# A change to a kernel

A Trainium2 kernel in Tile. Each change is traced through the code before it is run; then its result is given, and at the end why.

## The inputs

From the reference program:

~~~python
D_MODEL = 1024
BATCH = 1
SEQ = 512
DEPTH = 2
GRID_W = 64
CTX_LEN = 256
N_EVEN = (DEPTH + 1) // 2
N_ODD = DEPTH // 2
N_MOD = 6
NORM_EPS = 1e-6
W_A = D_MODEL // 2
HY_ORDER = 2
HY_SHORT = 3
HY_BANDS = 16
HY_EMB = 2 * HY_BANDS + 1
HY_FFN = 64
HY_TARGET = 1e-2
HY_FAST_PCT = 0.3
HY_SLOW_PCT = 1.5
W_B = D_MODEL // 2
SGU_GROUPS = 4
SGU_DH = W_B // SGU_GROUPS
CHUNK = 128
D_RNN = ((4 * D_MODEL // 3 + 127) // 128) * 128
RG_HEADS = 16
RG_DH = D_RNN // RG_HEADS
RG_CONV = 4
RG_C = 8.0
D_FF = ((8 * D_MODEL // 3 + 255) // 256) * 256
kernel_name = 'hybrid_hyena_sgu_rglru_dit_block'
~~~

The reference program's inputs, by name, type and shape:

~~~text
x: float32 [1, 512, 1024]
c: float32 [1, 1024]
ctx: float32 [1, 256, 1024]
c_ctx: float32 [1024]
w_ada: float32 [2, 1024, 6144]
b_ada: float32 [2, 6144]
norm_mix_g: float32 [2, 1024]
norm_ffn_g: float32 [2, 1024]
w_in_even: float32 [1, 1024, 2560]
w_out_even: float32 [1, 1024, 1024]
hy_conv_w: float32 [1, 3, 1536]
hy_conv_b: float32 [1, 1536]
hy_f1_w: float32 [1, 33, 64]
hy_f1_b: float32 [1, 64]
hy_f2_w: float32 [1, 64, 64]
hy_f2_b: float32 [1, 64]
hy_f3_w: float32 [1, 64, 2048]
hy_f3_b: float32 [1, 2048]
hy_sin_freq: float32 [1, 64]
hy_skip: float32 [1, 2, 512]
sgu_ln_g: float32 [1, 512]
sgu_w: float32 [1, 4, 128, 128]
sgu_b: float32 [1, 4, 128]
w_in_odd: float32 [1, 1024, 2816]
rg_conv_w: float32 [1, 4, 1408]
rg_conv_b: float32 [1, 1408]
rg_wa: float32 [1, 2, 16, 88, 88]
rg_ba: float32 [1, 2, 1408]
rg_wx: float32 [1, 2, 16, 88, 88]
rg_bx: float32 [1, 2, 1408]
rg_lam: float32 [1, 2, 1408]
w_out_odd: float32 [1, 1408, 1024]
w_ffn_in: float32 [2, 1024, 5632]
w_ffn_out: float32 [2, 2816, 1024]
final_norm_g: float32 [1024]
~~~

## The kernel

This version passes the check below. Parts that the changes do not touch are left out, as marked.

~~~python
import math
import numpy as np
import concourse.bass as bass
import concourse.tile as tile
from concourse import mybir
from concourse.masks import make_identity
F32 = mybir.dt.float32
F32R = mybir.dt.float32r
I32 = mybir.dt.int32
AF = mybir.ActivationFunctionType
ALU = mybir.AluOpType
PSUM = bass.MemoryType.PSUM
DRAM = bass.MemoryType.DRAM
P = 128
D = 1024
KD = D // P
LX = 512
LC = 256
T = LC + LX
DFF = 2816
NPAIR = DFF // P
DR = 1408
NR = DR // P
RDH = 88
# ... lines 25 to 28 left out
BLK0 = ((0, 512), (512, T))
BLK1 = ((LC, 512), (512, T))
def segs(t0, t1):
    return [(max(a, t0), min(b, t1), v) for a, b, v in ((0, LC, 1), (LC, T, 0)) if max(a, t0) < min(b, t1)]
def cols(x, a, b):
    if not isinstance(x, tuple):
        return x[:, a:b]
    return x[0][:, a:b] if b <= LC else x[1][:, a - LC:b - LC]
# ... lines 37 to 63 left out
def constants():
# ... lines 65 to 78 left out
    for L, s in ((LX, "x"), (LC, "c")):
        th = 2 * np.pi * (np.arange(L) + 0.5) / (2 * L)
# ... lines 81 to 97 left out
def layout(i):
    a = {}
    g = {k: np.asarray(v) for k, v in i.items()}
    xt = np.concatenate([g["ctx"][0], g["x"][0]], 0).T
# ... lines 102 to 115 left out
    a["woe"] = wtiles(g["w_out_even"][0])
    a["wio"] = wtiles(g["w_in_odd"][0])
# ... lines 118 to 137 left out
def program(tc, A, out):
# ... lines 139 to 142 left out
    def op(name, side="left", **kw):
        cm = tc.tile_pool(name=name, bufs=1, side=side, **kw)
        opened.append(cm)
        return cm, cm.__enter__()
    def cl(cm):
        opened.remove(cm)
        cm.__exit__(None, None, None)
    _, cst = op("cst")
    _, wp = op("wp")
    W = {"pre": 0, "n": 0, "slots": [wp, wp, wp]}
    _, ps = op("ps", space=PSUM)
    _, dr = op("dr", space=DRAM)
    cnt = [0]
    def nm(s):
        cnt[0] += 1
        return f"{s}_{cnt[0]}"
    def mmt():
        return ps.tile([P, 2, 512], F32, tag="mm", bufs=2, name=nm("mm"))
    def smt():
        return ps.tile([P, 512], F32, tag="sm", bufs=4, name=nm("sm"))
    prm = cst.tile([P, NPC], F32, name="prm")
    nc.sync.dma_start(prm, A["prm"])
# ... lines 165 to 171 left out
    def load_w(src, n, rows=P):
        raw = wp.tile([P, 1024], F32, tag="raw", bufs=3, name=nm("raw"))
        nc.sync.dma_start(raw[:rows, :n], src)
        return raw
    def conv_w(raw, n, hi=None, lo=None, rows=P):
        if hi is None:
            p_ = W["slots"][W["n"] % len(W["slots"])]
            b_ = W["slots"].count(p_)
            W["n"] += 1
            hi = p_.tile([P, 1024], F32R, tag="whi", bufs=b_, name=nm("whi"))
            lo = p_.tile([P, 1024], F32R, tag="wlo", bufs=b_, name=nm("wlo"))
        act.copy(hi[:rows, :n], raw[:rows, :n])
        dve.tensor_sub(lo[:rows, :n], raw[:rows, :n], f(hi)[:rows, :n])
        return hi, lo
    def split_w(src, n, hi=None, lo=None, rows=P):
        with tc.high_priority(offset=W["pre"] if hi is None else 0):
            return conv_w(load_w(src, n, rows), n, hi, lo, rows)
    def split(hi, lo, src):
        act.copy(hi, src)
        dve.tensor_sub(lo, src, f(hi))
    def mm3(outs, terms):
        n = len(terms)
        for k, (wh, wl, xh, xl) in enumerate(terms):
            for pi, (w, x) in enumerate(((wh, xh), (wh, xl), (wl, xh))):
                for o, xx in zip(outs, x):
                    pe.matmul(o, w, xx, start=(k == 0 and pi == 0), stop=(k == n - 1 and pi == 2))
    def apply_w(w, ks, xhi, xlo, outs, cols):
        wh, wl = w
        mm3(outs, [(wh[:, k * P:(k + 1) * P], wl[:, k * P:(k + 1) * P],
                    [xhi[k][:, a:b] for a, b in cols], [xlo[k][:, a:b] for a, b in cols]) for k in ks])
# ... lines 202 to 216 stand in the diff
        t = pl.tile([P, n], F32, tag=tag + "t", name=nm("nt"))
        dve.tensor_scalar(v, src, scale, eps, op0=ALU.mult, op1=ALU.add)
        yi = y.bitcast(I32)
        dve.tensor_single_scalar(yi, v.bitcast(I32), 1, op=ALU.logical_shift_right)
        dve.tensor_scalar(yi, yi, -1, 0x5F3759DF, op0=ALU.mult, op1=ALU.add)
        dve.tensor_scalar_mul(v, v, -0.5)
        for _ in range(3):
            dve.tensor_mul(t, y, v)
            dve.tensor_mul(t, t, y)
            dve.scalar_tensor_tensor(y, t, 1.5, y, op0=ALU.add, op1=ALU.mult)
        return y
# ... lines 228 to 250 stand in the diff
                act.copy(sb, self.ps)
                pt = smt()
                for q in range(4):
                    pe.transpose(pt[:, P * q:P * (q + 1)], sb[:, P * q:P * (q + 1)], ident)
                m = cst.tile([P, 2, 16], F32, name=f"mod{l}{r}")
                for v in range(2):
                    dve.tensor_add(m[:, v, :].rearrange("p (j q) -> p j q", q=4),
                                   pt.rearrange("p (q j s) -> p j q s", q=4, j=4)[:, :, :, v],
                                   pc(f"b_ada{l}")[:, 16 * r:16 * r + 16].rearrange("p (j q) -> p j q", q=4))
                mod[l][r] = m
        def steps(self):
            def step(k):
                def go():
                    self.load(k)
                    self.mm(k)
                return go
            return [step(k) for k in range(KD)]
    def ab(l, which):
        g = pc(f"mix_g{l}" if which == "mix" else f"ffn_g{l}")
        sc = mod[l][0][:, :, 8:16] if which == "mix" else mod[l][2][:, :, 0:8]
        sh = mod[l][0][:, :, 0:8] if which == "mix" else mod[l][1][:, :, 8:16]
        a = cst.tile([P, 2, 8], F32, name=f"A{l}{which}")
        for v in range(2):
            dve.scalar_tensor_tensor(a[:, v, :], sc[:, v, :], 1.0, g, op0=ALU.add, op1=ALU.mult)
        return a, sh
    class Norm:
        def __init__(self, pl, blks):
            self.pl, self.blks, self.s, self.b = pl, blks, {}, {}
        def sumsq(self, m, xm, b, late=True):
# ... lines 280 to 288 stand in the diff
                (dve if late else pool).tensor_add(self.s[b], self.s[b], q)
        def stats(self, b):
            t0, t1 = self.blks[b]
            n = (t1 - t0) // P
            pst = smt()
            for i in range(n):
                pe.matmul(pst[:, i:i + 1], self.s[b][:, P * i:P * (i + 1)], ones, start=True, stop=True)
            with tc.high_priority(offset=60):
                self.y = newton(self.pl, pst[:, 0:n], n, 1.0 / D, EPS, f"nr{b}")
        def bc(self, b):
            t0, t1 = self.blks[b]
            self.b[b] = smt()
# ... lines 301 to 333 stand in the diff
        hh = [pl.tile([P, T], F32R, tag=f"hh{k}", name=nm("hh")) for k in range(KD)]
        hl = [pl.tile([P, T], F32R, tag=f"hl{k}", name=nm("hl")) for k in range(KD)]
        return hh, hl
    def flat(m):
        return m.rearrange("p a b -> p (a b)")
    def outs0(m):
        m = flat(m)
        return [m[:, a:b] for a, b in BLK0]
    SEGC = [(0, LC), (LC, T)]
    HALF = [(0, 384), (384, 768)]
    cm_h, hp = op("h")
    cm_ada, ada["p"] = op("ada")
    cm_zb, zb = op("zb", "right")
    cm_kf, kf = op("kf", "right")
    cm_nt, ntp = op("nt", "right")
    mlp = kf.tile([64, T + 131], F32, tag="K0", name="mlp")
    nc.sync.dma_start(mlp, A["mlp"])
# ... lines 351 to 355 left out
    ktr = [load_w(A["kt"][i], 1024) for i in range(2)]
    ktc = kf.tile([P, 512], F32, name="ktc")
    nc.sync.dma_start(ktc, A["ktc"])
    x0 = [zb.tile([P, T], F32, tag=f"z{12 + k}", name=f"x0_{k}") for k in range(KD)]
    def sin_layer(dst, w, src, b):
        m = mmt()
        a = kf.tile([64, T], F32, tag="K1", name=nm("sa"))
        for i, (c0, c1) in enumerate(HALF):
            pe.matmul(m[0:64, i, 0:384], w, src[:, c0:c1], start=True, stop=True)
        for i, (c0, c1) in enumerate(HALF):
            v = a[:, c0:c1]
            n = kf.tile([64, 384], F32, tag="pf", bufs=2, name=nm("sn"))
            dve.tensor_scalar(v, m[0:64, i, 0:384], fb[:, b:b + 1], fb[:, 2:3], op0=ALU.add, op1=ALU.mult)
            dve.tensor_scalar(n, v, 1.0 / (2 * math.pi), MAGIC, op0=ALU.mult, op1=ALU.add)
            dve.tensor_scalar(n, n, MAGIC, None, op0=ALU.subtract)
            dve.scalar_tensor_tensor(v, n, -6.28125, v, op0=ALU.mult, op1=ALU.add)
            dve.scalar_tensor_tensor(v, n, -(2 * math.pi - 6.28125), v, op0=ALU.mult, op1=ALU.add)
            dve.tensor_scalar(v, v, 3.1415925, -3.1415925, op0=ALU.min, op1=ALU.max)
            act.activation(v if dst is None else dst[:, c0:c1], v, AF.Sin)
# ... lines 375 to 377 left out
    act.activation(sct[:, :, 0], pc("c")[:, 0:8], AF.Silu)
    act.activation(sct[:, :, 1], pc("c")[:, 8:16], AF.Silu)
# ... lines 380 to 384 left out
    for s in "xc":
        for order in range(2):
            nfil[s, order] = cst.tile([P, 4], F32, name=f"nf{s}{order}")
            for ft in range(4 if s == "x" else 2):
                kdram[s, order, ft] = dr.tile([P, 3, 512], F32, name=f"kd{s}{order}{ft}")
    class Spectrum:
        def __init__(self, L, order, half):
            self.L, self.order, self.half = L, order, half
            self.s = "x" if L == LX else "c"
            self.c0 = 256 * half
        def load(self):
            L, c0 = self.L, self.c0
            nt, base = L // P, 0 if L == LX else 4
# ... lines 398 to 402 left out
        def taps(self):
            L, s, c0 = self.L, self.s, self.c0
# ... lines 405 to 416 left out
                    lo = kf.tile([P, 2, 256], F32R, tag="pl", bufs=5, name=nm("pl"))
                    hi = kf.tile([P, 2, 256], F32R, tag="ph", bufs=5, name=nm("ph"))
                else:
                    pf = kf.tile([P, 2, 256], F32, tag="pl", bufs=5, name=nm("pf"))
# ... lines 421 to 438 left out
        def transform(self, fqs=None, norm=True):
            L, s, c0, pm = self.L, self.s, self.c0, self.pm
            nt, nf = L // P, L // 2 // P
            for fq in range(nf) if fqs is None else fqs:
                kt = [kf.tile([P, 3, 256], F32, tag=f"K{i}", bufs=1, name=nm("K")) for i in range(2)]
                for ri in range(2):
                    m = smt().rearrange("p (a b) -> p a b", a=2)
                    for par in range(2):
                        tts = range(par * nt // 2, (par + 1) * nt // 2)
                        if L == LX:
                            cs = [slice(tt * 256 + fq * P, tt * 256 + (fq + 1) * P) for tt in tts]
                            mm3([m[:, par, :]], [(kth[ri][:, c], ktl[ri][:, c], [pm[tt][ri][0]], [pm[tt][ri][1]])
                                                 for c, tt in zip(cs, tts)])
# ... lines 452 to 456 left out
                    act.copy(e, m[:, 0, :])
# ... lines 458 to 462 left out
                for i in range(2):
                    act.mul(kt[i][:, 2, :], kt[i][:, 0, :], -1.0)
                    nc.gpsimd.dma_start(kdram[s, self.order, fq + i * nf][:, :, c0:c0 + 256], kt[i])
            if not norm:
                return
            pn = smt()
# ... lines 469 to 471 left out
            dve.tensor_copy(nfil[s, self.order][:, 2 * self.half:2 * self.half + 2], y)
    nrm = Norm(ntp, BLK0)
    hh, hl = htiles(hp)
    sp_ = {(s, o, h): Spectrum(LX if s == "x" else LC, o, h) for s in "xc" for o in range(2) for h in range(2)}
# ... lines 476 to 478 left out
    ada0.mm(0)
    for i in range(2):
        conv_w(ktr[i], 1024, kth[i], ktl[i])
    for k in range(4):
        nc.sync.dma_start(x0[k], A["xs"][k])
    ada0.load(2)
    for k in range(4, KD):
        nc.sync.dma_start(x0[k], A["xs"][k])
    sin_layer(hd2[0:64, :], f2w, hd1, 1)
    ada0.mm(1)
    ada0.load(3)
    s00.taps()
    ada0.mm(2)
    ada0.load(4)
    s01.load()
    for k in range(4):
        for b in range(2):
            nrm.sumsq(k, x0[k], b, b == 1)
    ada0.mm(3)
    ada0.load(5)
    s00.transform([0], False)
    ada0.mm(4)
    ada0.load(6)
    for k in range(4, KD):
        for b in range(2):
            nrm.sumsq(k, x0[k], b, b == 1)
    s00.transform([1])
    ada0.mm(5)
    ada0.load(7)
    s01.taps()
    nrm.stats(0)
    ada0.mm(6)
# ... lines 511 to 517 stand in the diff
    sp_["c", 0, 0].taps()
    z = {}
    def ztile(c):
        z[c] = (zb if c >= 12 else za).tile([P, T], F32, tag=f"z{c}", name=f"z{c}")
        return z[c]
    yh, yl = [None] * KD, [None] * KD
    def y_split(k, hi_slot, lo_slot, src):
        yh[k] = (zb if k >= 4 else za).tile([P, T], F32R, tag=hi_slot, name=f"yh{k}")
        yl[k] = (zb if k >= 4 else za).tile([P, T], F32R, tag=lo_slot, name=f"yl{k}")
        split(yh[k], yl[k], src)
    def gelu2(dst, segs_ps, pl):
        t = pl.tile([P, T], F32, tag="gl", bufs=1, name=nm("gl"))
        for pa, (c0, c1) in segs_ps:
            act.activation(t[:, c0:c1], pa, AF.Square)
        lo_, hi_ = segs_ps[0][1][0], segs_ps[-1][1][1]
        pool.tensor_scalar(t[:, lo_:hi_], t[:, lo_:hi_], 0.044715, 1.0, op0=ALU.mult, op1=ALU.add)
        for pa, (c0, c1) in segs_ps:
            dve.tensor_mul(t[:, c0:c1], t[:, c0:c1], pa)
        act.activation(t[:, lo_:hi_], t[:, lo_:hi_], AF.Tanh, scale=SQ2PI)
        for pa, (c0, c1) in segs_ps:
            dve.scalar_tensor_tensor(dst[:, c0:c1], t[:, c0:c1], 1.0, pa, op0=ALU.add, op1=ALU.mult)
# ... lines 539 to 545 stand in the diff
            gelu2(zt, [(m[:, 0:T], (0, T))], glp)
            return
        act.activation(zt, m[:, 0:T], AF.Identity, bias=hcb[:, c:c + 1], scale=hcw[:, 12 + c:13 + c])
        for c0, c1 in SEGC:
            dve.scalar_tensor_tensor(zt[:, c0 + 1:c1], m[:, c0:c1 - 1], hcw[:, c:c + 1], zt[:, c0 + 1:c1],
                                     op0=ALU.mult, op1=ALU.add)
            dve.scalar_tensor_tensor(zt[:, c0:c1 - 1], m[:, c0 + 1:c1], hcw[:, 24 + c:25 + c], zt[:, c0:c1 - 1],
                                     op0=ALU.mult, op1=ALU.add)
    def z_chunk(c):
        m = mmt()
        linear(A["wie"][c], KD, hh, hl, outs0(m), BLK0)
        z_evac(c, flat(m))
    def sgu():
# ... lines 559 to 561 left out
        for n in range(6):
            pt = smt()
            for c in range(4):
                pe.transpose(pt[:, c * P:(c + 1) * P], z[16 + c][:, n * P:(n + 1) * P], ident)
            act.copy(vt[:, n, :], pt)
# ... lines 567 to 571 left out
        for n in range(6):
            dve.tensor_scalar(vt[:, n, :], vt[:, n, :], ag[:, n, 0:1], rh[:, n:n + 1],
                              op0=ALU.subtract, op1=ALU.mult)
        for g in range(4):
            m = mmt().rearrange("p a b -> p (a b)")
            for n in range(6):
                pe.matmul(m[:, n * P:(n + 1) * P], vt[:, n, g * P:(g + 1) * P], sgw[:, g, :], start=True, stop=True)
            s = sg.tile([P, T], F32, tag="sgs", bufs=1, name=nm("sgs"))
            dve.scalar_tensor_tensor(s.rearrange("p (n q) -> p n q", q=P), m[:, 0:T].rearrange("p (n q) -> p n q", q=P),
                                     pc("ln_g")[:, g:g + 1], sgb[:, g:g + 1, :].to_broadcast([P, 6, P]),
                                     op0=ALU.mult, op1=ALU.add)
            u = z[12 + g]
            dve.scalar_tensor_tensor(u, s, 0.5, u, op0=ALU.mult, op1=ALU.mult)
            y_split(4 + g, f"z{16 + g}", f"z{11 + g}" if g else "zx", u)
    cm_gl, glp = op("gl")
# ... lines 587 to 593 stand in the diff
    gelu2(ztile(18), list(zip(m3, BLK0)), glp)
    todo = [("c", 0, 0), ("x", 1, 0), ("x", 1, 1), ("c", 0, 1), ("c", 1, 0), ("c", 1, 1)]
    for i, c in enumerate((19, 12, 13, 14, 15)):
        sp_[todo[i]].transform()
        sp_[todo[i + 1]].load()
        sp_[todo[i + 1]].taps()
        z_chunk(c)
        fill.pop(0)()
    sp_[todo[5]].transform()
    cl(cm_nt)
    cl(cm_kf)
    cm_za, za = op("za", "right")
# ... lines 606 to 608 left out
    nc.sync.dma_start(sgw, A["sw"])
    nc.sync.dma_start(sgb, A["sb"].broadcast_to([P, 512]).rearrange("p (g q) -> p g q", g=4))
    for c in range(4):
        z_chunk(c)
        fill.pop(0)()
    sgu()
    cl(cm_sg)
    cl(cm_gl)
    cm_dt, dtp = op("dt", "right")
    for c in range(4, 9):
        z_chunk(c)
        fill.pop(0)()
        if c < 6:
            fill.pop(0)()
    assert not fill
    cl(cm_ada)
    W["pre"] = 100
    cm_eo, eop = op("eo", "right")
# ... lines 627 to 629 left out
    nc.sync.dma_start(dtc, A["dtc"])
    for i in range(4):
        split_w(A["dt"][i], 1024, dth[i], dtl[i])
    skip = pc("skip")
    def fold_in(zt, s0, L):
        eo = eop.tile([P, 2, 256], F32, tag="eoc", bufs=1, name=nm("eoc"))
        h = L // 2
        a = zt[:, s0:s0 + h]
        b = zt[:, s0 + h:s0 + L][:, ::-1]
# ... lines 639 to 641 left out
    def epilogue(order, c, pab, s0, L, s):
        h = L // 2
        ev = hy.tile([P, 2, 256], F32, tag="ev", bufs=1, name=nm("ev"))
        act.activation(ev[:, :, 0:h], pab, AF.Copy, scale=nfil[s, order][:, c:c + 1])
# ... lines 646 to 648 left out
        v = z[c][:, s0:s0 + L]
        dve.scalar_tensor_tensor(cv[:, 0:L], v, skip[:, 4 * order + c:4 * order + c + 1], cv[:, 0:L],
                                 op0=ALU.mult, op1=ALU.add)
        g1 = z[4 + c][:, s0:s0 + L]
# ... lines 653 to 669 left out
    def fwd_x(order, half, eo):
        ys = []
        for ft in range(4):
# ... lines 673 to 682 left out
            t1 = hy.tile([P, 2, 256], F32, tag="t1", bufs=2, name=nm("t1"))
# ... lines 684 to 701 left out
    def fold_c():
        eo = eop.tile([P, 2, 512], F32, tag="eo", bufs=2, name=nm("eoC"))
        m = mmt()
        for c in range(4):
            e = fold_in(z[c], 0, LC)
            for q in range(2):
                pe.transpose(m[:, q, c * P:(c + 1) * P], e[:, q, 0:P], ident)
        act.copy(eo, m)
        return eo
    def fwd_c(order, eo):
        y = hy.tile([P, 2, 2, 512], F32, tag="YC", bufs=1, name=nm("YC"))
        for ft in range(2):
            kk = hy.tile([P, 3, 512], F32, tag="kk", bufs=2, name=nm("kkC"))
            nc.sync.dma_start(kk, kdram["c", order, ft])
            m = mmt()
# ... lines 717 to 719 left out
            for h in range(2):
                cs = slice(h * 256, h * 256 + 256)
                t1 = hy.tile([P, 2, 256], F32, tag="t1", bufs=2, name=nm("t1"))
                t2 = hy.tile([P, 2, 256], F32, tag="t2", bufs=1, name=nm("t2"))
                dve.tensor_mul(t1, kk[:, 0:2, cs], m[:, 0:1, cs].to_broadcast([P, 2, 256]))
                dve.tensor_mul(t2, kk[:, 1:3, cs], m[:, 1:2, cs].to_broadcast([P, 2, 256]))
                pool.tensor_add(y[:, ft, :, cs], t1, t2)
        return y
    def inv_c(order, y):
        for c in range(4):
            pab = smt()[:, 0:256].rearrange("p (a b) -> p a b", a=2)
# ... lines 731 to 735 left out
            epilogue(order, c, pab, 0, LC, "c")
# ... lines 737 to 741 left out
    cl(cm_h)
# ... lines 743 to 754 left out
    ex = fold_x(1)
    inv_c(1, yc)
    inv_x(1, 0, y0)
    y1 = fwd_x(1, 1, ex)
    inv_x(1, 1, y1)
    cl(cm_hy)
    cl(cm_eo)
# ... lines 762 to 773 stand in the diff
        nc.sync.dma_start(t[0], A["xs"][k, :, 0:LC])
        nc.sync.dma_start(t[1], A["xs"][k, :, LC:T])
        xt.append(t)
    def residual(m, mod_g, pa, blk):
        t0, t1 = blk
        for s0, s1, v in segs(t0, t1):
            x = cols(xt[m], s0, s1)
            dve.scalar_tensor_tensor(x, pa[:, s0 - t0:s1 - t0], mod_g[:, v, m:m + 1], x, op0=ALU.mult, op1=ALU.add)
    def out_proj(*a, **kw):
        for _ in out_units(*a, **kw):
            pass
    def out_units(src, ks, xhi, xlo, off, mod_g, blks, nr=None, post=None):
        held = {}
        plan = [(m, b) for m in range(KD) for b in range(2)]
        if nr:
            h = KD - 4
            plan = [(m, b) for m in range(h) for b in range(2)] + [(m, b) for b in range(2) for m in range(h, KD)]
        for m, b in plan:
            if m not in held:
                held[m] = split_w(src(m), len(ks) * P)
            t0, t1 = blks[b]
            pa = smt()[:, 0:t1 - t0]
            apply_w(held[m], ks, xhi, xlo, [pa], [(t0 - off, t1 - off)])
            residual(m, mod_g, pa, blks[b])
            if nr:
                nr.sumsq(m, xt[m], b, m > 4)
                if b == 1 and m == KD - 4:
                    nr.stats(0)
                if b == 1 and m == KD - 2:
                    nr.bc(0)
# ... lines 804 to 873 stand in the diff
    cq2 = c2.tile([P, 22], F32, name="cq2")
    hba = c2.tile([RDH, 64], F32, name="hba")
    nc.sync.dma_start(hba, A["hb"])
    zz, nn, rr, ee, ss = sp
    dve.tensor_scalar_mul(zz, lam, -1.0)
    dve.tensor_tensor(zz, zz, lam, op=ALU.min)
    dve.tensor_scalar(zz, zz, -100.0, None, op0=ALU.max)
    dve.tensor_scalar(nn, zz, 1.0 / math.log(2.0), MAGIC, op0=ALU.mult, op1=ALU.add)
    dve.tensor_scalar(nn, nn, MAGIC, -126.0, op0=ALU.subtract, op1=ALU.max)
    dve.scalar_tensor_tensor(rr, nn, -0.693359375, zz, op0=ALU.mult, op1=ALU.add)
    dve.scalar_tensor_tensor(rr, nn, 0.693359375 - math.log(2.0), rr, op0=ALU.mult, op1=ALU.add)
    dve.tensor_scalar(ee, rr, 1.0 / 5040.0, 1.0 / 720.0, op0=ALU.mult, op1=ALU.add)
    for cf in (1.0 / 120.0, 1.0 / 24.0, 1.0 / 6.0, 0.5, 1.0, 1.0):
        dve.tensor_mul(ee, ee, rr)
        dve.tensor_scalar(ee, ee, cf, None, op0=ALU.add)
    ni = c2.tile([P, 22], I32, name="ni")
    dve.tensor_scalar(nn, nn, 127.0, 8388608.0, op0=ALU.add, op1=ALU.mult)
    dve.tensor_copy(ni, nn)
    dve.tensor_mul(ee, ee, ni.bitcast(F32))
    dve.tensor_scalar(ss, ee, 2.0, None, op0=ALU.add)
# ... lines 894 to 896 left out
    dve.tensor_scalar(ee, rr, 2.0 / 15.0, 2.0 / 13.0, op0=ALU.mult, op1=ALU.add)
    for cf in (11.0, 9.0, 7.0, 5.0, 3.0, 1.0):
        dve.tensor_mul(ee, ee, rr)
        dve.tensor_scalar(ee, ee, 2.0 / cf, None, op0=ALU.add)
    dve.tensor_mul(ee, ee, ss)
    dve.tensor_scalar(zz, lam, -1.0, 0.0, op0=ALU.mult, op1=ALU.max)
    dve.tensor_add(ee, ee, zz)
    dve.tensor_scalar_mul(cq, ee, 2.0)
# ... lines 905 to 923 stand in the diff
            act.activation(x[:, c0:c1], m, AF.Identity, bias=rcb[:, j:j + 1], scale=rcw[:, 22 + j:23 + j])
        for m, (c0, c1) in zip(ms, SEGC):
            for kk, sh in ((0, -2), (1, -1), (3, 1)):
                w = rcw[:, kk * NR + j:kk * NR + j + 1]
                a, b = (c0 - sh, c1) if sh < 0 else (c0, c1 - sh)
                dve.scalar_tensor_tensor(x[:, a:b], m[:, a + sh - c0:b + sh - c0], w, x[:, a:b],
                                         op0=ALU.mult, op1=ALU.add)
        XL[j] = x
        for _, h, c0, h0, n in rg_pieces(j=j):
            if h not in HX:
                HX[h] = rg.tile([RDH, T], F32, tag="hx", bufs=2, name=nm("hx"))
            nc.sync.dma_start(HX[h][h0:h0 + n, :], x[c0:c0 + n, :])
    def xl_units(j):
        job, m = xl_job(j)
        for k in range(KD):
            for b in range(2):
                job.mm(b, k)
            if k == KD - 1:
                xl_evac(j, m)
            yield
# ... lines 944 to 950 stand in the diff
                PG[j] = pg
            yield
    def gate(pg):
        gt = yp.tile([P, LX], F32, tag="gt", bufs=1, name=nm("gt"))
        act.activation(gt, pg, AF.Square)
        pool.tensor_scalar(gt, gt, 0.044715, 1.0, op0=ALU.mult, op1=ALU.add)
        dve.tensor_mul(gt, gt, pg)
        act.activation(gt, gt, AF.Tanh, scale=SQ2PI)
        dve.scalar_tensor_tensor(gt, gt, 1.0, pg, op0=ALU.add, op1=ALU.mult)
# ... lines 960 to 969 stand in the diff
    cm_rg = opened[-1]
    for j in range(2):
        xl_evac(j, jobs[j][1])
    def h3(t):
        return t.rearrange("p (a b) -> p a b", a=2)
    def head_units(h):
        if h % 2 == 0:
            HW[0] = split_w(A["rgw"][:, h // 2], 8 * RDH, rows=RDH)
        wh, wl = HW[0]
        x = HX.pop(h)
        xh = wx.tile([P, 1024], F32R, tag="whi", bufs=1, name=nm("xh"))[0:RDH, 0:T]
        xl = wx.tile([P, 1024], F32R, tag="wlo", bufs=1, name=nm("xlo"))[0:RDH, 0:T]
        split(xh, xl, x)
        for d in range(2):
            t = rg.tile([RDH, 2, T], F32, tag="tg", bufs=2, name=nm("tg"))
            for mi in range(2):
                m = mmt()
                c = (h % 2 * 4 + d * 2 + mi) * RDH
                mm3([m[0:RDH, 0, 0:384], m[0:RDH, 1, 0:384]],
                    [(wh[0:RDH, c:c + RDH], wl[0:RDH, c:c + RDH],
                      [xh[:, c0:c1] for c0, c1 in HALF], [xl[:, c0:c1] for c0, c1 in HALF])])
                b = 32 * mi + 16 * d + h
                act.activation(h3(t[:, mi, :]), m[0:RDH, :, 0:384], AF.Tanh, bias=hba[:, b:b + 1], scale=0.5)
                if mi == 0:
                    yield
            for j, _, c0, h0, n in rg_pieces(h=h):
                if (j, d) not in TH:
                    TH[j, d] = rg.tile([P, 2, T], F32, tag="th", bufs=4, name=nm("th"))
                nc.sync.dma_start(TH[j, d][c0:c0 + n], t[h0:h0 + n])
            yield
    def rg_chunk(j):
        x = XL.pop(j)
        gt = gate(PG.pop(j))
        tt = rg.tile([P, 2, T], F32, tag="T", bufs=1, name=nm("T"))
        pend = []
        for d in range(2):
            th = TH.pop((j, d))
            r, i = th[:, 0, :], th[:, 1, :]
            ci = 11 * d + j
            act.activation(tt[:, d], r, AF.Tanh, bias=cq[:, ci:ci + 1], scale=cq[:, ci:ci + 1])
            act.activation(r, r, AF.Exp, bias=cq2[:, ci:ci + 1], scale=cq2[:, ci:ci + 1])
            pool.tensor_scalar(r, r, 1.0, 1.0, op0=ALU.mult, op1=ALU.add)
# ... lines 1012 to 1014 left out
            pool.tensor_scalar(a, a, -1.0, 1.0, op0=ALU.mult, op1=ALU.add)
            dve.scalar_tensor_tensor(i, i, 1.0, x, op0=ALU.add, op1=ALU.mult)
            pool.tensor_mul(i, i, r1)
            pend.append((r, i, a))
        act.activation(tt, tt, AF.Sqrt)
        hs = []
        for d, (r, i, a) in enumerate(pend):
# ... lines 1022 to 1024 left out
            if d == 0:
                dve.tensor_tensor_scan(h, a, b, 0.0, op0=ALU.mult, op1=ALU.add)
            else:
                dve.tensor_tensor_scan(h[:, 0:LC][:, ::-1], a[:, 0:LC][:, ::-1], b[:, 0:LC][:, ::-1], 0.0,
                                       op0=ALU.mult, op1=ALU.add)
                dve.tensor_tensor_scan(h[:, LC:T][:, ::-1], a[:, LC:T][:, ::-1], b[:, LC:T][:, ::-1], h[:, 0:1],
                                       op0=ALU.mult, op1=ALU.add)
            hs.append(h)
        y = hs[0][:, LC:T]
        pool.tensor_add(y, y, hs[1][:, LC:T])
        pool.tensor_mul(y, y, gt)
        a = yp.tile([P, LX], F32R, tag="yh", bufs=6, name=nm("yh"))
        b = yp.tile([P, LX], F32R, tag="yl", bufs=6, name=nm("yl"))
        split(a, b, y)
        return a, b
    yh, yl = [], []
    def w_out(k0, k1, nr=None):
        return out_units(lambda m: A["woo"][m, :, k0:k1, :], range(k1 - k0), yh[k0:k1], yl[k0:k1], LC, g4, BLK1, nr)
    W["slots"].remove(wx)
    def mix(hs, fill, nf):
        hu = [u for h in hs for u in [h] * 4]
        done = 0
        gens = {h: head_units(h) for h in hs}
        for i, h in enumerate(hu):
            next(gens[h], None)
            while done < nf * (i + 1) // len(hu):
                next(fill, None)
                done += 1
        for h in hs:
            for _ in gens[h]:
                pass
        for _ in fill:
# ... lines 1057 to 1063 left out
    mix(heads(0), chain(xl_units(2), pg_units(0), pg_units(1)), 20)
    for j in range(NR):
        a, b = rg_chunk(j)
        yh.append(a)
        yl.append(b)
        gens, n = [], 0
        if j + 3 < NR:
            gens.append(xl_units(j + 3))
            n += 8
        if 0 < j + 1 < NR and j:
            gens.append(pg_units(j + 1))
            n += 8
        if j in (4, 7, 10):
            gens.append(w_out(j - 4, j - 1))
            n += 16
        hs = heads(j + 1) if j + 1 < NR else []
# ... lines 1080 to 1091 stand in the diff
            nrm.bc(b)
        for k in range(KD):
            o = nrm.pl.tile([P, 256], F32, tag="o", bufs=4, name=nm("o"))
            dve.scalar_tensor_tensor(o, cols(xt[k], t0, t1), pc("fin_g")[:, k:k + 1], nrm.b[b][:, 0:256],
                                     op0=ALU.mult, op1=ALU.mult)
            nc.sync.dma_start(out[k, :, t0 - LC:t1 - LC], o)
    for cm in reversed(list(opened)):
        cl(cm)
def kernel(**inputs):
# ... lines 1101 to 1104 left out
    arrays, A = {}, {}
    for name, a in host.items():
        arrays[f"in_{name}_dram"] = a
        A[name] = nc.dram_tensor(f"in_{name}_dram", a.shape, mybir.dt.from_np(a.dtype), kind="ExternalInput").ap()
    out = nc.dram_tensor("out_0_dram", (KD, P, LX), F32, kind="ExternalOutput").ap()
    with tile.TileContext(nc, schedule_with_timeline_sim=True) as tc:
        program(tc, A, out)
# ... lines 1112 to 1114 left out
~~~

## The check

Each version is built for the chip and then run in the instruction-level simulator with its race detector on. The run must end, and the outputs must be finite and agree with the reference within bounds. A version can fail by a data race, a semaphore race, a deadlock, NaN or inf, wrong values, a read of memory that it has not written, or a refusal by the build. The simulator fills memory that was never written with NaN and refuses most reads of bytes that still belong to an earlier tile. Tile gives a tile its slot at its first write; tiles of one tag take their slots in the order in which the code first writes them, while other ready work may be reordered; a deadlock over slots is found when the kernel is built. The race detector takes semaphore waits and drains, with what follows from them, as order. Queue order serves between TensorE's matmuls and transposes, except in the row-tile case below; on another engine it does not order a compute instruction's write after an earlier compute instruction's read, whatever the distance. It also counts as data races, when nothing orders them, two engines on one PSUM bank and 32-partition quadrant, reads included; two matmuls from different row tiles of one tiling mode into one bank and quadrant; and two Pool instructions in which different Q7 cores both read or both write the same 16 partitions, the cores being counted from each operand's start partition. A wait on an engine's compute instruction covers its earlier compute instructions. Most reads of SBUF or PSUM bytes last written under another tensor's name are refused, padding included.

## Change 1, to the kernel above

~~~diff
--- before.py
+++ after.py
@@ -202,15 +202,19 @@
     def linear(src, nk, xhi, xlo, outs, cols):
         apply_w(split_w(src, nk * P), range(nk), xhi, xlo, outs, cols)
     class Job:
-        def __init__(self, src, nk, xhi, xlo, outs, cols, w=None):
+        def __init__(self, src, nk, x, outs, w=None):
             self.w = w or split_w(src, nk * P)
-            self.nk, self.xhi, self.xlo, self.outs, self.cols = nk, xhi, xlo, outs, cols
+            self.nk, self.x, self.outs, self.n = nk, x, outs, [0] * len(outs)
         def mm(self, b, k):
             wh, wl = self.w
-            (a, z_), o = self.cols[b], self.outs[b]
-            for pi, (w, x) in enumerate(((wh, self.xhi), (wh, self.xlo), (wl, self.xhi))):
-                pe.matmul(o, w[:, k * P:(k + 1) * P], x[k][:, a:z_],
-                          start=(k == 0 and pi == 0), stop=(k == self.nk - 1 and pi == 2))
+            xh, xl = self.x(b, k)
+            n = self.n[b]
+            self.n[b] += 1
+            for pi, (w, x) in enumerate(((wh, xh), (wh, xl), (wl, xh))):
+                pe.matmul(self.outs[b], w[:, k * P:(k + 1) * P], x,
+                          start=(n == 0 and pi == 0), stop=(n == self.nk - 1 and pi == 2))
+    def blocks(hh, hl, cols):
+        return lambda b, k: (hh[k][:, cols[b][0]:cols[b][1]], hl[k][:, cols[b][0]:cols[b][1]])
     def newton(pl, src, n, scale, eps, tag):
         v = pl.tile([P, n], F32, tag=tag + "v", name=nm("nv"))
         y = pl.tile([P, n], F32, tag=tag + "y", name=nm("ny"))
@@ -228,23 +232,25 @@
     sct = cst.tile([P, KD, 32], F32, name="sct")
     dve.memset(sct, 0.0)
     mod = [[None] * 3, [None] * 3]
-    ada = {"b": 3}
+    ada = {"b": 3, "w": 1024}
     class Ada:
         def __init__(self, l, r):
             self.l, self.r, self.w = l, r, {}
         def load(self, k):
-            for h in range(2):
-                w = ada["p"].tile([P, 1024], F32, tag="ada", bufs=ada["b"], name=nm("ada"))
-                c0 = 2048 * self.r + 1024 * h
-                nc.sync.dma_start(w, A["w_ada"][self.l, P * k:P * (k + 1), c0:c0 + 1024])
-                self.w[k, h] = w
+            n = ada["w"]
+            for h in range(2048 // n):
+                w = ada["p"].tile([P, n], F32, tag="ada", bufs=ada["b"], name=nm("ada"))
+                c0 = 2048 * self.r + n * h
+                nc.sync.dma_start(w, A["w_ada"][self.l, P * k:P * (k + 1), c0:c0 + n])
+                for q in range(n // 512):
+                    self.w[k, (n * h) // 512 + q] = w[:, 512 * q:512 * (q + 1)]
         def mm(self, k):
             l, r = self.l, self.r
             if k == 0:
                 self.ps = smt()
             for q in range(4):
                 pe.matmul(self.ps[32 * q:32 * q + 32, :], sct[:, k, :],
-                          self.w[k, q // 2][:, 512 * (q % 2):512 * (q % 2) + 512],
+                          self.w[k, q],
                           start=(k == 0), stop=(k == KD - 1))
             if k == KD - 1:
                 sb = ada["p"].tile([P, 512], F32, tag="ada", bufs=ada["b"], name=nm("adas"))
@@ -280,9 +286,9 @@
             t0, t1 = self.blks[b]
             w = t1 - t0
             if m == 0:
-                q = self.s[b] = self.pl.tile([P, w], F32, tag=f"ssum{b}", name=nm("ssum"))
+                q = self.s[b] = self.pl.tile([P, 384 if b else 512], F32, tag=f"ssum{b}", name=nm("ssum"))[:, :w]
             else:
-                q = self.pl.tile([P, w], F32, tag="sq", bufs=2, name=nm("sq"))
+                q = self.pl.tile([P, 512], F32, tag="sq", bufs=2, name=nm("sq"))[:, :w]
             for s0, s1, _ in segs(t0, t1) if isinstance(xm, tuple) else [(t0, t1, 0)]:
                 act.activation(q[:, s0 - t0:s1 - t0], cols(xm, s0, s1), AF.Square)
             if m:
@@ -301,33 +307,35 @@
             for i in range((t1 - t0) // P):
                 pe.matmul(self.b[b][:, P * i:P * (i + 1)], self.y[:, i:i + 1].to_broadcast([P, P]), ident,
                           start=True, stop=True)
-        def mods(self, l, which, xt, hh, hl):
+        def mods(self, l, which, xt, dst):
             self.a, self.sh = ab(l, which)
-            self.x, self.hh, self.hl = xt, hh, hl
+            self.x, self.dst = xt, dst
         def apply(self, b, k):
             t0, t1 = self.blks[b]
-            ta = self.pl.tile([P, 512], F32, tag="ta", bufs=2, name=nm("ta"))
-            hh, hl = self.hh[k], self.hl[k]
-            sg_ = segs(t0, t1)
-            for s0, s1, v in sg_:
-                dve.scalar_tensor_tensor(ta[:, s0 - t0:s1 - t0], cols(self.x[k], s0, s1), self.a[:, v, k:k + 1],
-                                         self.b[b][:, s0 - t0:s1 - t0], op0=ALU.mult, op1=ALU.mult)
-            for s0, s1, v in sg_:
-                act.activation(hh[:, s0:s1], ta[:, s0 - t0:s1 - t0], AF.Identity, bias=self.sh[:, v, k:k + 1])
-            for s0, s1, v in sg_:
-                dve.scalar_tensor_tensor(hl[:, s0:s1], ta[:, s0 - t0:s1 - t0], self.sh[:, v, k:k + 1],
-                                         f(hh)[:, s0:s1], op0=ALU.add, op1=ALU.subtract)
-        def start(self, jobs):
-            for k in range(KD):
+            self.ta = ta = self.pl.tile([P, 512], F32, tag="ta", bufs=2, name=nm("ta"))
+            hh, hl = self.dst(b, k)
+            sg_ = [(s0, s1, slice(s0 - t0, s1 - t0), v) for s0, s1, v in segs(t0, t1)]
+            for s0, s1, c, v in sg_:
+                dve.scalar_tensor_tensor(ta[:, c], cols(self.x[k], s0, s1), self.a[:, v, k:k + 1], self.b[b][:, c],
+                                         op0=ALU.mult, op1=ALU.mult)
+            for _, _, c, v in sg_:
+                act.activation(hh[:, c], ta[:, c], AF.Identity, bias=self.sh[:, v, k:k + 1])
+            for _, _, c, v in sg_:
+                dve.scalar_tensor_tensor(hl[:, c], ta[:, c], self.sh[:, v, k:k + 1], f(hh[:, c]),
+                                         op0=ALU.add, op1=ALU.subtract)
+        def start(self, jobs, order=range(KD), then=None):
+            for i, k in enumerate(order):
                 self.apply(0, k)
                 for j in jobs:
                     j.mm(0, k)
-                if k == 3:
+                if i == 3:
                     self.stats(1)
-                if k == 6:
+                if i == 6:
                     self.bc(1)
-            for k in range(KD):
+            for k in order:
                 self.apply(1, k)
+                if then:
+                    then(k)
                 for j in jobs:
                     j.mm(1, k)
     def htiles(pl):
@@ -511,7 +519,7 @@
     wz = {c: split_w(A["wie"][c], KD * P) for c in (16, 17, 18)}
     ada0.mm(7)
     nrm.bc(0)
-    nrm.mods(0, "mix", x0, hh, hl)
+    nrm.mods(0, "mix", x0, blocks(hh, hl, BLK0))
     s01.transform()
     manual.__exit__(None, None, None)
     sp_["c", 0, 0].load()
@@ -539,7 +547,7 @@
     hcw, hcb = pc("hcw"), pc("hcb")
     def z_job(c):
         m = mmt()
-        return Job(None, KD, hh, hl, outs0(m), BLK0, wz[c]), flat(m)
+        return Job(None, KD, blocks(hh, hl, BLK0), outs0(m), wz[c]), flat(m)
     def z_evac(c, m):
         zt = ztile(c)
         if c >= 12:
@@ -587,7 +595,7 @@
     fill = Ada(0, 1).steps() + Ada(0, 2).steps()
     jobs = [(c, *z_job(c)) for c in (16, 17)]
     m3 = [smt(), smt()[:, 0:T - 512]]
-    j3 = Job(None, KD, hh, hl, m3, BLK0, wz[18])
+    j3 = Job(None, KD, blocks(hh, hl, BLK0), m3, wz[18])
     nrm.start([j for _, j, _ in jobs] + [j3])
     for c, _, m in jobs:
         z_evac(c, m)
@@ -762,12 +770,14 @@
     cl(cm_dt)
     _, wx = op("wx")
     W["slots"].append(wx)
+    s2 = wx.tile([P, 512], F32, name="s2")
     _, c2 = op("c2")
     _, xp = op("x")
-    _, hp = op("hB")
     cm_xc, xc = op("xc")
     cm_ada, ada["p"] = op("adaB")
-    cm_nt, ntp = op("ntB", "right")
+    ada["w"] = 512
+    cm_nt, ntp = op("ntB")
+    cm_g, gp = op("g0")
     xt = []
     for k in range(KD):
         t = xc.tile([P, LC], F32, name=f"xc_{k}"), xp.tile([P, LX], F32, name=f"x_{k}")
@@ -804,70 +814,142 @@
             if post and b == 1:
                 post()
             yield
-    nrm = Norm(ntp, BLK0)
-    out_proj(lambda m: A["woe"][m], [4, 5, 6, 7, 0, 1, 2, 3], yh, yl, 0, mod[0][1][:, :, 0:8], BLK0, nrm)
-    def ffn(l, blks, nrm, parts, fill, closing):
-        off = blks[0][0]
-        n = T - off
-        hh, hl = htiles(hp)
-        nrm.mods(l, "ffn", xt, hh, hl)
+    FB0 = ((0, 384), (384, T))
+    nrm = Norm(ntp, FB0)
+    out_proj(lambda m: A["woe"][m], [4, 5, 6, 7, 0, 1, 2, 3], yh, yl, 0, mod[0][1][:, :, 0:8], FB0, nrm)
+    cl(cm_za)
+    cl(cm_zb)
+    def ffn(l, blks, nrm, ntp, gp, hf, slots, parts, fill, done, nblks):
+        off, h = blks[0][0], blks[0][1] - blks[0][0]
+        n = 2 * h
+        KH = KD // 2
+        n0, n1 = slice(0, h), slice(h, n)
+        def gt(name, i, dt=F32R):
+            return gp.tile([P, n], dt, tag=f"{name}{i}", name=nm(name))
+        def two(pl, w, tag):
+            return [pl.tile([P, w], F32R, tag=tag + x, name=nm(tag + x)) for x in "hl"]
+        B1 = [two(hf, h, f"b{k}") for k in range(KD)]
+        B22 = [two(hf, h, f"c{k}") for k in range(KH)]
+        TT = [two(hf, 4 * h, f"t{k}") for k in range(KH)]
+        tmp = [[gt(x, i) for x in ("gh", "gl")] for i in range(2)]
+        def dst(b, k):
+            if b == 0:
+                return B1[k]
+            if k >= KH:
+                return B22[k - KH]
+            return [t[:, (k % 2) * h:(k % 2 + 1) * h] for t in tmp[k // 2]]
+        nrm.mods(l, "ffn", xt, dst)
+        hv = {}
+        def combine(k):
+            r = k % KH
+            if k < KH:
+                hv[r] = gt("gh", 2 + r % 2, F32)
+            v = hv[r]
+            pool.tensor_scalar(v[:, n1] if k >= KH else v[:, n0], nrm.ta[:, n0], 1.0, nrm.sh[:, 0, k:k + 1],
+                               op0=ALU.mult, op1=ALU.add)
+            if k < KH:
+                return
+            ta, tb = gt("gl", 2, F32), gt("gl", 3, F32)
+            pool.tensor_sub(ta[:, n0], v[:, n0], f(B1[r][0]))
+            pool.tensor_sub(tb[:, n0], v[:, n1], v[:, n0])
+            pool.tensor_sub(ta[:, n0], ta[:, n0], f(B1[r][1]))
+            pool.tensor_sub(ta[:, n1], v[:, n1], ta[:, n0])
+            pool.tensor_sub(tb[:, n1], f(B1[k][0]), ta[:, n1])
+            pool.tensor_add(tb[:, n1], tb[:, n1], f(B1[k][1]))
+            th, tl = TT[r]
+            split(th[:, 0:n], tl[:, 0:n], ta)
+            split(th[:, n:2 * n], tl[:, n:2 * n], tb)
+        def job(src, o):
+            return Job(src, KD, dst, o)
+        s = gp.tile([P, n], F32, name=nm("s"))
+        def halves(m):
+            return [m[:, 0, n0], m[:, 1, n0]]
         def post():
             if fill:
                 fill.pop(0)()
-        def pair(j):
-            pA = mmt()
-            if l == 0:
-                pB = mmt()
-                oA, oB, vA, vB = outs0(pA), outs0(pB), flat(pA)[:, 0:T], flat(pB)[:, 0:T]
+        wi = A[f"wfi{l}"]
+        mA, mB = mmt(), mmt()
+        o1 = [smt()[:, n0] for _ in range(2)]
+        order = [k for r in range(KH) for k in (r, r + KH)]
+        nrm.start([job(wi[0], halves(mA)), job(wi[NPAIR], halves(mB)), job(wi[1], o1)], order, combine)
+        def split_g(s, i):
+            a, b = gt("gh", i), gt("gl", i)
+            split(a, b, s)
+            return a, b
+        def plain(j, i):
+            m = mB
+            if j:
+                m = mmt()
+                jb = job(wi[NPAIR + 1], halves(m))
+                for k in order:
+                    for b in range(2):
+                        jb.mm(b, k)
+                for b in range(2):
+                    act.activation(s[:, b * h:b * h + h], o1[b], AF.Silu)
             else:
-                vA, vB = pA[:, 0, :], pA[:, 1, :]
-                oA, oB = [[q[:, a - off:b - off] for a, b in blks] for q in (vA, vB)]
-            return (vA, vB), (A[f"wfi{l}"][j], oA), (A[f"wfi{l}"][NPAIR + j], oB)
-        def mkjob(src, o):
-            return Job(src, KD, hh, hl, o, blks)
-        def whole(src, o, v):
-            if l == 0:
-                linear(src, KD, hh, hl, o, blks)
-            else:
-                linear(src, KD, hh, hl, [v], [(off, T)])
-        v0, a0_, b0_ = pair(0)
-        o1 = [smt()[:, 0:b - a] for a, b in blks]
-        nrm.start([mkjob(*a0_), mkjob(*b0_), mkjob(A[f"wfi{l}"][1], o1)])
-        for c in closing:
-            cl(c)
-        cm_n, ntp = op(f"nt{l}C", "right")
-        cm_g, gp = op(f"g{l}", "right")
-        mx = max(b - a for a, b in parts)
+                act.activation(s.rearrange("p (a b) -> p a b", a=2), mA[:, :, n0], AF.Silu)
+            v = s.rearrange("p (a b) -> p a b", a=2)
+            dve.tensor_mul(v, v, m[:, :, n0])
+            return split_g(s, i)
+        def seven(j, i):
+            with tc.high_priority(offset=W["pre"]):
+                ra, rb = load_w(wi[j], 1024), load_w(wi[NPAIR + j], 1024)
+                a1, a2, b1, b2 = ra[:, 0:512], ra[:, 512:1024], rb[:, 0:512], rb[:, 512:1024]
+                wa = conv_w(ra, 1024)
+                pool.tensor_sub(a1, a1, b1)
+                pool.tensor_sub(s2, b2, a1)
+                pool.tensor_add(b1, b1, b2)
+                pool.tensor_sub(a2, a2, s2)
+                w2 = conv_w(s2, 512)
+                wb = conv_w(rb, 1024)
+                wc = conv_w(ra, 1024)
+            m = mmt()
+            a, b, c = smt()[:, n0], m[:, 0, n0], m[:, 1, n0]
+            def prod(o, w, half, xs, first):
+                for r in range(KH):
+                    ws = slice((half * KH + r) * P, (half * KH + r + 1) * P)
+                    xh, xl = xs(r)
+                    for pi, (y, x) in enumerate(((w[0], xh), (w[0], xl), (w[1], xh))):
+                        pe.matmul(o, y[:, ws], x, start=(first and r == 0 and pi == 0),
+                                  stop=(r == KH - 1 and pi == 2))
+            def T_(i_):
+                return lambda r: [t[:, i_ * h:(i_ + 1) * h] for t in TT[r]]
+            p1 = ntp.tile([P, 512], F32, tag="sq", bufs=2, name=nm("p1"))[:, n0]
+            p6 = ntp.tile([P, 512], F32, tag="ta", bufs=2, name=nm("p6"))[:, n0]
+            prod(b, w2, 0, T_(1), True)
+            act.copy(p6, b)
+            prod(a, wa, 0, lambda r: B1[r], True)
+            act.copy(p1, a)
+            pool.tensor_add(p6, p6, p1)
+            prod(c, wb, 0, T_(0), True)
+            act.copy(p5, c)
+            pool.tensor_add(p5, p5, p1)
+            prod(b, wc, 0, T_(2), False)
+            dve.tensor_add(p5, p5, b)
+            prod(a, wa, 1, lambda r: B1[KH + r], False)
+            act.activation(s[:, n0], a, AF.Silu)
+            prod(c, wc, 1, lambda r: B22[r], False)
+            dve.tensor_add(s[:, n1], p6, c)
+            act.activation(s[:, n1], s[:, n1], AF.Silu)
+            prod(b, wb, 1, T_(3), False)
+            dve.tensor_add(p1, p1, b)
+            dve.tensor_mul(s[:, n1], s[:, n1], p5)
+            dve.tensor_mul(s[:, n0], s[:, n0], p1)
+            return split_g(s, i)
+        p5 = ntp.tile([P, 512], F32, tag="ssum0", name=nm("p5"))[:, n0]
         for p0, p1 in parts:
-            gh, gl = [], []
+            gs = []
             for j in range(p0, p1):
-                aA = None
-                if j == 0:
-                    vA, vB = v0
-                elif j == 1:
-                    (_, vB), _, b_ = pair(1)
-                    whole(*b_, vB)
-                    aA = list(zip(o1, [(a - off, b - off) for a, b in blks]))
-                else:
-                    (vA, vB), a_, b_ = pair(j)
-                    whole(*a_, vA)
-                    whole(*b_, vB)
-                s = gp.tile([P, n], F32, tag="s", bufs=2, name=nm("s"))
-                for pa, (c0, c1) in aA or [(vA, (0, n))]:
-                    act.activation(s[:, c0:c1], pa, AF.Silu)
-                dve.tensor_mul(s, s, vB)
-                a = gp.tile([P, n], F32R, tag="gh", bufs=mx, name=nm("gh"))
-                b = gp.tile([P, n], F32R, tag="gl", bufs=mx, name=nm("gl"))
-                split(a, b, s)
-                gh.append(a)
-                gl.append(b)
+                i = (j + 2) % slots if j < 2 else (j - p0)
+                gs.append(plain(j, i) if j < 2 else seven(j, i))
                 post()
             last = p1 == NPAIR
-            nr = Norm(ntp, blks) if last else None
-            out_proj(lambda m: A[f"wfo{l}"][m, :, p0:p1, :], range(p1 - p0), gh, gl, off, mod[l][2][:, :, 8:16], blks,
-                     nr, post)
-        cl(cm_g)
-        return cm_n, nr
+            if last:
+                done()
+            nr = Norm(ntp, nblks) if last else None
+            out_proj(lambda m: A[f"wfo{l}"][m, :, p0:p1, :], range(p1 - p0), [a for a, _ in gs], [b for _, b in gs], off,
+                     mod[l][2][:, :, 8:16], nblks if last else blks, nr)
+        return nr
     lam = pc("lam")
     sp = [c2.tile([P, 22], F32, name=f"sp{i}") for i in range(5)]
     cq = c2.tile([P, 22], F32, name="cq")
@@ -905,19 +987,22 @@
     dve.tensor_scalar_mul(cq2, ee, -4.0)
     dve.tensor_scalar_mul(hba, hba, 0.5)
     fill = Ada(1, 0).steps() + Ada(1, 1).steps() + Ada(1, 2).steps()
-    cm_nt, nrm = ffn(0, BLK0, nrm, [(0, 8), (8, 16), (16, 22)], fill, [cm_nt, cm_za, cm_zb])
+    cm_hf, hf = op("hf0")
+    nrm = ffn(0, FB0, nrm, ntp, gp, hf, 4, [(0, 2)] + [(i, i + 4) for i in range(2, NPAIR, 4)], fill,
+              lambda: cl(cm_hf), BLK0)
     for s in fill:
         s()
+    cl(cm_g)
+    cm_h, hp = op("h1", "right")
     hh, hl = htiles(hp)
-    nrm.mods(1, "mix", xt, hh, hl)
-    cl(cm_ada)
+    nrm.mods(1, "mix", xt, blocks(hh, hl, BLK0))
     g4 = c2.tile([P, 2, 8], F32, name="g4")
     dve.tensor_scalar_mul(g4, mod[1][1][:, :, 0:8], 0.25)
     rcw, rcb = pc("rcw"), pc("rcb")
     XL, HX, HW, TH = {}, {}, {}, {}
     def xl_job(j):
         m = [smt()[:, 0:LC], smt()]
-        return Job(A["wio"][NR + j], KD, hh, hl, m, SEGC), m
+        return Job(A["wio"][NR + j], KD, blocks(hh, hl, SEGC), m), m
     def xl_evac(j, ms):
         x = rg.tile([P, T], F32, tag="xl", bufs=4, name=nm("xl"))
         for m, (c0, c1) in zip(ms, SEGC):
@@ -944,7 +1029,7 @@
     PG = {}
     def pg_units(j):
         pg = smt()
-        job = Job(A["wio"][j], KD, hh, hl, [pg], [(LC, T)])
+        job = Job(A["wio"][j], KD, blocks(hh, hl, [(LC, T)]), [pg])
         for k in range(KD):
             job.mm(0, k)
             if k == KD - 1:
@@ -960,10 +1045,12 @@
         return gt
     jobs = []
     for j in range(2):
-        m = flat(mmt())
-        jobs.append((Job(A["wio"][NR + j], KD, hh, hl, [m[:, a:b] for a, b in BLK0], BLK0), [m[:, a:b] for a, b in SEGC]))
+        mm_ = mmt()
+        m = flat(mm_)
+        jobs.append((Job(A["wio"][NR + j], KD, blocks(hh, hl, BLK0), outs0(mm_)), [m[:, a:b] for a, b in SEGC]))
     nrm.start([j for j, _ in jobs])
     cl(cm_nt)
+    cl(cm_ada)
     cl(cm_xc)
     cm_y, yp = op("y")
     _, rg = op("rg", "right")
@@ -1080,12 +1167,15 @@
         mix(hs, chain(*gens), n)
     W["slots"].append(wx)
     cl(cm_rg)
+    cl(cm_h)
     cm_nt, ntp = op("ntD", "right")
+    cm_g, gp = op("g1", "right")
     nrm = Norm(ntp, BLK1)
     for _ in w_out(9, NR, nrm):
         pass
     cl(cm_y)
-    cm_nt, nrm = ffn(1, BLK1, nrm, [(0, 8), (8, 16), (16, 22)], [], [cm_nt])
+    cm_hf, hf = op("hf1", "right")
+    nrm = ffn(1, BLK1, nrm, ntp, gp, hf, 8, [(0, 8), (8, 16), (16, 22)], [], lambda: cl(cm_hf), BLK1)
     for b, (t0, t1) in enumerate(BLK1):
         if b:
             nrm.stats(b)
~~~

### Trace

1. Inventory, in diff order.
 - `Job` takes an accessor `x(b,k)` and counts calls per block in `self.n`; `blocks` builds accessors.
 - `Ada` gains a load width `ada["w"]`, keyed by 512-column quarter.
 - `Norm` uses fixed-width tiles sliced to `w`. `mods`/`apply` take `dst`. `start` takes an order and a `then` hook.
 - The callers `z_job`, `j3`, `xl_job`, `pg_units` are adapted.
 - Pools: `s2` in `wx`; `hB` removed; `adaB`, `ntB`, `g0` on the left, later `hf0`; `h1`, `g1`, `hf1` on the right.
 - `ffn` is rewritten with seven products per pair. Tags `gh{i}`, `gl{i}` are in `gp`, and `b`, `c`, `t` in `hf`. Calls: layer 0 `slots`=4 with parts (0,2),(2,6)…(18,22); layer 1 `slots`=8 with parts (0,8),(8,16),(16,22).

2. `Job.mm`. With `order` = 0,4,1,5,2,6,3,7, is `start` given to the first issued matmul of a block? `n = self.n[b]` is 0 on the first call whatever k is, and 7 on the last, so start and stop sit at the ends. For the old ascending callers n equals k. Closed.

3. `Ada`. With w=1024: h=0 fills q 0,1 and h=1 fills 2,3. With w=512: h=0..3 fill 0..3. `mm` reads `self.w[k, q]`, written by the `load(k)` before it. Each step loads four tiles on three slots at w=512. The q=0 matmul waits only for its own load, and after it the slot is free for q=3's load; no cycle.

4. `apply`. Blocks FB0 are 384 wide; block 0 holds columns 0–256 (v=1) and 256–384 (v=0), and the slices `c` are relative to t0. `blocks` gives views from t0, so `hh[:, c]` is right for the older callers too. Block 1 is entirely v=0, so `nrm.sh[:, 0, k:k + 1]` in `combine` names the right shift.

5. `combine`, k=0 then k=4. k=0 writes hv[0][n0] = B12. k=4 writes v[n1] = B22, then ta[n0] = B12−B11 = T1, tb[n0] = B22−B12 = T3, ta[n1] = B22−T1 = T2, tb[n1] = B21−T2. B11 and B21 were written in the block-0 loop. `TT` holds T1,T2,T3,−T4 in that order, all four quarters written. Every operand is SBUF, legal for Pool.

6. `seven` weights. wa=(A11|A12); then a1=A11−A21=S3, s2=A22−S3=S2, b1=S1, a2=A12−S2=S4. So w2=S2, wb=(S1|A22), wc=(S3|S4).
 - p6=P6+P1; p5=P5+P1+P6+P7=C22; a=P1+P2=C11; s[n1]=p6+P5+P3=C12; p1=P1+P6+P7−P4=C21. The algebra is right.

7. PSUM in `seven`. a, b and c sit in three banks, each with one start matmul. Are resumed groups with `start=False` after a stop legal? The Trainium skill states that `last_mm` has no observable effect and the bits stay set until the next `first_mm`, so they add. Copies between them are reads that Tile orders. Closed.

8. Startup PSUM, layer 0. mA and mB take both `mm` slots. `sm` has b[0], o1[0], pst of `stats(1)` and b[1]; o1[1], first written in the block-1 loop, takes a slot freed by then, such as that of pst, which is read by `newton` and freed. `plain(0)` frees mA and mB by reading them. `plain(1)` gets its `mmt()` then. No cycle.

9. Pool closing. Left nesting is wx, c2, x, xc, adaB, ntB, g0, hf0; the closes are hf0 (in `done`), g0, then nt, ada, xc. On the right, rg closes before h1, and hf1 is opened last. The orders nest. Layer 0 space: hf 24,576+12,288+49,152 = 86,016 B, gp 27,648 B, plus the others; `cst` sizes are partly left out, so no total can be formed.

10. Tags `gh`/`gl`, layer 0. `gs` slots come from `i = (j + 2) % slots if j < 2 else (j - p0)`. j=0 gives 2, j=1 gives 3; that part ends at 2 and its `out_proj` reads them. Part (2,6): j=2..5 give 0..3, so gh2 is taken again at j=4, after the first part's `out_proj` in code order. Tags gh0/gh1 held `tmp`, last read in `plain(1)`. Part (18,22) again gives 0..3. Fine.

11. Tags, layer 1, first part (0,8), slots 8. j=0: (0+2)%8=2. j=1: 3. j=2: j−p0=2. j=3: 3. j=7: 7. Do j=0 and j=2 share one slot while both are live?
 - `gt` makes `gp.tile(..., tag=f"{name}{i}")` with no `bufs`, and `op` opens the pool with `bufs=1`. gh2 and gl2 have one slot each.
 - The tiles of j=0 are kept in `gs[0]`, and `out_proj(..., range(p1 - p0), [a for a, _ in gs], ...)` reads them only after all eight pairs.

12. Is another order able to free it? gs[0] is released after its reads for every m and both blocks, m=7 included. `apply_w` for m=0 accumulates over k=0..7, so it needs gs[2]. gs[2] is written by `split_g(s, 2)` for j=2, and `act.copy(hi, src)` needs the gh2 slot. The m=7 matmul cannot overtake: `pa = smt()` has four slots, each freed only after `residual` reads a finished sum, which needs gs[2]. So gs[2] waits for gs[0]'s release, and that release waits for gs[2]. The same holds for gh3 with j=1 and j=3. Nothing printed breaks the cycle.

13. Later parts. (8,16) gives 0..7 and (16,22) gives 0..5, distinct within a part; never reached.

14. Weighing. Algebra, flags, writers and pool nesting close. The slot cycle in layer 1 is certain on every schedule and is met while the kernel is built, before any value can be compared. An SBUF refusal remains possible because the `cst` size is not fully shown. The forecast is a deadlock over the slots gh2/gl2 and gh3/gl3.

Verdict before the run: it deadlocks (chance of passing: 3 in 100).

### Result

The version deadlocked.

~~~text
DeadlockException: Deadlock detected!
Tile gh_2157_13311 (needed by I-13313, InstTensorCopy from kernel.py::190) is waiting for a slot of tag 'gh2' of pool 'g1' (bufs=1); all of that tag's slots are held by gh_2135_13121.
Tile whi_2193_13575 (needed by I-13577, InstTensorCopy from kernel.py::183) is waiting for a slot of tag 'whi' of pool 'wp' (bufs=3); all of that tag's slots are held by whi_2165_13331, whi_2181_13459, whi_2183_13463.
Tile raw_2208_13701 (needed by I-13702, InstDMACopy from kernel.py::174) is waiting for a slot of tag 'raw' of pool 'wp' (bufs=3); all of that tag's slots are held by raw_2191_13571, raw_2192_13573, raw_2207_13699.
If the tiles on a line above must be live at the same time, raise bufs= for their tag or give some of them another tag.
  line 1200, in kernel: with tile.TileContext(nc, schedule_with_timeline_sim=True) as tc:
~~~

## Trying a fix

Steps 11 and 12 found it: gh_2157_13311 is the `split_g(s, 2)` output of layer 1's j=2, and gh_2135_13121, holding 'gh2' of 'g1' (bufs=1), is that of j=0. The whi and raw lines are queues behind it. The whole first part needs one numbering.

~~~diff
--- before.py
+++ after.py
@@ -941,5 +941,5 @@
             gs = []
             for j in range(p0, p1):
-                i = (j + 2) % slots if j < 2 else (j - p0)
+                i = (j + 2) % slots if p0 == 0 else (j - p0)
                 gs.append(plain(j, i) if j < 2 else seven(j, i))
                 post()
~~~

Layer 1's first part now takes 2,3,4,5,6,7,0,1, all distinct; 0 and 1 come at j=6 and j=7, after `plain(1)` has read `tmp`. Layer 0 keeps 2,3 and then 0 to 3. No tile or byte is added. The risk is what the deadlock hid: a race in the product sums, or a value bound. The algebra and accumulation flags held in steps 6 and 7, so a pass is likely. Chance of passing: 82 in 100.

The patched version stopped with an error in the simulator.

~~~text
RuntimeError: I-5228: start=False matmul into sm_843_5171 outside an open accumulation group in that PSUM bank (none started, already stopped, or the data belongs to another group): missing start=True?
~~~

### A second try, on top of the first

The run shows the first fault gone: the kernel was built, and a fault that the deadlock hid now shows. The `sm` tile sm_843_5171 fits `a` of `seven`. Counting numbers from it, two for `p1` and `p6`, 12 matmuls per `prod` and the five copies and adds between, puts I-5228 at the first matmul of `prod(a, wa, 1, ..., False)`. `prod(a, wa, 0, ..., True)` had set stop at r=3, pi=2, so the group was already stopped; step 7 was wrong to pass this for the simulator. `c` is resumed once and `b` twice in the same way. The repair here leaves no resumed group. Leaving them open would make the copies read open groups; starting each product afresh and summing in SBUF needs neither.

~~~diff
--- before.py
+++ after.py
@@ -906,10 +906,10 @@
             m = mmt()
             a, b, c = smt()[:, n0], m[:, 0, n0], m[:, 1, n0]
-            def prod(o, w, half, xs, first):
+            def prod(o, w, half, xs):
                 for r in range(KH):
                     ws = slice((half * KH + r) * P, (half * KH + r + 1) * P)
                     xh, xl = xs(r)
                     for pi, (y, x) in enumerate(((w[0], xh), (w[0], xl), (w[1], xh))):
-                        pe.matmul(o, y[:, ws], x, start=(first and r == 0 and pi == 0),
+                        pe.matmul(o, y[:, ws], x, start=(r == 0 and pi == 0),
                                   stop=(r == KH - 1 and pi == 2))
             def T_(i_):
@@ -917,23 +917,25 @@
             p1 = ntp.tile([P, 512], F32, tag="sq", bufs=2, name=nm("p1"))[:, n0]
             p6 = ntp.tile([P, 512], F32, tag="ta", bufs=2, name=nm("p6"))[:, n0]
-            prod(b, w2, 0, T_(1), True)
+            prod(b, w2, 0, T_(1))
             act.copy(p6, b)
-            prod(a, wa, 0, lambda r: B1[r], True)
+            prod(a, wa, 0, lambda r: B1[r])
             act.copy(p1, a)
             pool.tensor_add(p6, p6, p1)
-            prod(c, wb, 0, T_(0), True)
+            prod(c, wb, 0, T_(0))
             act.copy(p5, c)
-            pool.tensor_add(p5, p5, p1)
-            prod(b, wc, 0, T_(2), False)
-            dve.tensor_add(p5, p5, b)
-            prod(a, wa, 1, lambda r: B1[KH + r], False)
-            act.activation(s[:, n0], a, AF.Silu)
-            prod(c, wc, 1, lambda r: B22[r], False)
-            dve.tensor_add(s[:, n1], p6, c)
+            pool.tensor_add(s[:, n1], p6, p5)
+            prod(b, wc, 0, T_(2))
+            dve.tensor_add(p6, p6, b)
+            pool.tensor_add(p5, p5, p6)
+            prod(a, wa, 1, lambda r: B1[KH + r])
+            dve.tensor_add(s[:, n0], p1, a)
+            act.activation(s[:, n0], s[:, n0], AF.Silu)
+            prod(c, wc, 1, lambda r: B22[r])
+            dve.tensor_add(s[:, n1], s[:, n1], c)
             act.activation(s[:, n1], s[:, n1], AF.Silu)
-            prod(b, wb, 1, T_(3), False)
-            dve.tensor_add(p1, p1, b)
+            prod(b, wb, 1, T_(3))
+            dve.tensor_add(p6, p6, b)
             dve.tensor_mul(s[:, n1], s[:, n1], p5)
-            dve.tensor_mul(s[:, n0], s[:, n0], p1)
+            dve.tensor_mul(s[:, n0], s[:, n0], p6)
             return split_g(s, i)
         p5 = ntp.tile([P, 512], F32, tag="ssum0", name=nm("p5"))[:, n0]
~~~

Each of the seven products is now one group of 12 matmuls with its own start and stop, read before its bank is started again. C11=p1+P2, C12=(P6+P1)+P5+P3, C22=P5+(P6+P1+P7), and C21 adds -P4 to that last bracket. No tile or byte is added; each DVE add has one PSUM input. The remaining risk is a fault further on in the run, or a value bound missed by the seven-product sums; a pass is likely. Chance of passing: 80 in 100.

The patched version passed the check.

The pass confirms one numbering for the whole first part, with each product started afresh. The second try says "the five copies and adds between"; the printed lines hold six, and six lead to I-5228. The same count puts the first resumed matmul of `b`, in `prod(b, wc, 0, ...)`, at I-5215. That the message names I-5228 instead fits Tile moving other ready work ahead, but the order of the run is not printed. With the first patch, its patch cures both faults for the check and was not run on a chip. It gives up adding P2, P3, P7 and -P4 onto earlier products in PSUM. No other place needs mending. The run before it had shown that the numbering alone lets the kernel build; the second patch was not run alone.

## Why change 1 failed

Two rules decide the case. A tag of an SBUF or PSUM pool with `bufs=1` has one slot unless its tiles pass a larger `bufs=`, so tiles that one later consumer reads together need different tags or a large enough `bufs=` for their tag. That comes from `gt`, `op` and the first message. Before the change, `gh` and `gl` were single tags with `bufs=mx`, one slot for each pair of the longest part. In layer 0 the first part is only (0, 2), so the split at `j < 2` repeats no index there.

The second rule is the simulator's. A matmul that sets only `start` and `stop`, as all do here, and has `start=False` must fall inside an accumulation group that is open in its bank, and a group that has had its stop is closed. The change broke it in `seven`, where `a`, `b` and `c` were all stopped and then resumed. By the Trainium skill's PSUM page, the bits stay set after the last matmul of a group, so the resumed products would add on trn2; only the checker objects to that second fault. Before the change, no printed code resumed a group after its stop.

On a chip. The build stops while the instructions are being ordered, so no program exists and nothing reaches a chip.

The trace in hindsight. The forecast was right about the deadlock. Step 11 decided it by running the index for j=0 to 3 and j=7, and step 12 showed that no `out_proj` sum can finish early to free `gh2`.

Of the tags of `g1` the message names only `gh2`; the same cycle on `gl2`, `gh3` and `gl3` follows from the code but is not reported. Step 3's three slots rest on the printed `"b": 3`, with some lines left out.

The patched version uses the same pools and sizes, so its pass settles step 14's doubt over space. Step 7 asked whether a stopped group may be resumed and answered from the chip's bits alone. The simulator refuses it, so "Closed" was wrong for this check, and so was step 14's "flags ... close". The deadlock hid this until the index was mended.

To carry over. When a change computes tag names from an index in an SBUF or PSUM pool with `bufs=1` and passes no `bufs=` for the tiles, list the index for every trip of each part, for every caller's part sizes, and check that tiles kept for one later consumer never share a tag. Check each `start=False` matmul that sets only `start` and `stop` against the simulator's rule as well as the chip's: for the simulator its group must not have been stopped.
